# A change to a kernel

A Trainium2 kernel in Tile. Each change is traced through the code before it is run; then its result is given, and at the end why.

## The inputs

From the reference program:

~~~python
D_MODEL = 1024
BATCH = 1
SEQ = 512
DEPTH = 2
MIX_WIDTH = D_MODEL
ATTN_WIDTH = MIX_WIDTH // 2
POOL_WIDTH = MIX_WIDTH - ATTN_WIDTH
HEAD_DIM = 64
N_HEADS = ATTN_WIDTH // HEAD_DIM
N_KV_HEADS = 2
GROUP = N_HEADS // N_KV_HEADS
KV_WIDTH = N_KV_HEADS * HEAD_DIM
WINDOW = 128
BLOCK = 128
ROT_DIM = HEAD_DIM // 4
ROPE_THETA = 500000.0
POOL_WINDOWS = (2, 4, 8, 16)
N_POOL_GROUPS = len(POOL_WINDOWS)
POOL_GROUP_WIDTH = POOL_WIDTH // N_POOL_GROUPS
IN_WIDTH = ATTN_WIDTH + 2 * KV_WIDTH + POOL_WIDTH
D_FF = ((int(np.ceil(8 * D_MODEL / 3)) + 255) // 256) * 256
N_MOD = 6
EPS = 1e-6
NEG_INF = -1e30
DEPTH_2 = 1
HG_HEADS = 8
HG_DK = 128
HG_DV = D_MODEL // HG_HEADS
HG_DIM_K = HG_HEADS * HG_DK
HG_DIM_V = HG_HEADS * HG_DV
RET_HEADS = 4
RET_DK = 256
RET_DV = 256
RET_DIM_K = RET_HEADS * RET_DK
RET_DIM_V = RET_HEADS * RET_DV
ROPE_BASE = 10000.0
MAX_POS_OFFSET = 4096
CHUNK = 64
N_GROUPS = 4
EXPERTS_PER_GROUP = 8
N_EXPERTS = N_GROUPS * EXPERTS_PER_GROUP
def setup_inputs(seed=0):
    out = dict(first_inputs(seed))
    for name, value in second_inputs(seed + 1).items():
        if name != "x":
            out[name + "_2"] = value
    return out
def setup_inputs(seed=0):
    import zlib
    import numpy as np
    out = dict(_drawn_inputs(seed))
    spreads = {}
    factors = {'sinks': 2.987, 'b_group_2': 4.411, 'b_router_2': 2.768}
    for name, (base, spread) in spreads.items():
        noise = np.random.default_rng([zlib.crc32(name.encode()), seed]).standard_normal(out[name].shape)
        drawn = base * np.exp(spread * noise) if base else spread * noise
        out[name] = __import__('jax').numpy.asarray(drawn.astype(out[name].dtype))
    for name, factor in factors.items():
        out[name] = (out[name] * factor).astype(out[name].dtype)
    return out
~~~

## The kernel

This version passes the check below. Parts that the changes do not touch are left out, as marked.

~~~python
import math
from contextlib import ExitStack, contextmanager
import numpy as np
import concourse.bacc as bacc
import concourse.bass as bass
import concourse.tile as tile
from concourse import mybir
from concourse.bass_utils import run_bass_kernel_spmd
F32 = mybir.dt.float32
F32R = mybir.dt.float32r
BF16 = mybir.dt.bfloat16
I32 = mybir.dt.int32
U32 = mybir.dt.uint32
AF = mybir.ActivationFunctionType
OP = mybir.AluOpType
AX = mybir.AxisListType
PSUM = bass.MemoryType.PSUM
S = 512
D = 1024
KB = 8
# ... lines 21 to 25 left out
KE = 3
# ... lines 27 to 34 left out
def consts():
# ... lines 36 to 38 left out
    col = np.zeros((128, 1), np.float32)
# ... lines 40 to 58 left out
    return np.ascontiguousarray(np.concatenate([CONSTS[n] for n in CONST_COLS], axis=1))
class K:
# ... lines 61 to 63 left out
        self.sp = ctx.enter_context(tc.tile_pool(name="small", bufs=1))
# ... lines 65 to 70 left out
    def phase(self, name, side="left", **tags):
        with self.tc.tile_pool(name=name, bufs=1, side=side, reuse_waits="tile") as pool:
            for t, b in tags.items():
                self.tags[t] = (pool, b)
            old, self.ph = getattr(self, "ph", None), pool
            yield
            self.ph = old
            for t in tags:
                del self.tags[t]
    def blk(self, tag, dt=F32, name="b", shape=(128, 512)):
        self.n += 1
        pool, bufs = self.tags[tag]
        return pool.tile(list(shape), dt, tag=tag, bufs=bufs, name=f"{name}{self.n}")
# ... lines 84 to 86 left out
    def ps(self, name="ps", tag="acc"):
        self.n += 1
        return self.pp.tile([128, 512], F32, tag=tag, bufs=self.PS[tag], name=f"{name}{self.n}")
    def small(self, shape, tag, dt=F32, bufs=2):
        self.n += 1
        return self.sp.tile(shape, dt, tag=tag, bufs=bufs, name=f"{tag}{self.n}")
    def raw(self):
        return self.blk("raw", F32, "raw", (128, 2048))
    def split_into(self, hi, lo, src, parts=1, low=None):
        nc = self.nc
        low = low or nc.vector
        w = src.shape[-1] // parts
        for i in range(parts):
            s = slice(i * w, (i + 1) * w)
# ... lines 101 to 106 stand in the diff
        r = self.raw()
        for dst, src in aps(r):
# ... lines 109 to 116 stand in the diff
                lv = lo.rearrange("p (k h c) -> p k h c", k=nk, h=2)
            else:
                rv = r[:, :nk * 256].rearrange("p (k b c) -> p b k c", k=nk, b=2)[:, b]
                hv = hi.rearrange("p (k c) -> p k c", k=nk)
                lv = lo.rearrange("p (k c) -> p k c", k=nk)
            n = nk // self.parts
            for k in (slice(i, i + n) for i in range(0, nk, n)):
                nc.scalar.activation(hv[:, k], rv[:, k], AF.Copy)
# ... lines 125 to 146 left out
        self.ident = self.c["ident"]
# ... lines 148 to 150 left out
        nc.vector.tensor_scalar(self.rot, self.ident, 0.0, None, op0=OP.mult)
# ... lines 152 to 158 left out
    def vecs(self, name, rows, defer=False):
# ... lines 160 to 176 left out
    def sincos(self, pos, inv, nm, tag="U"):
# ... lines 178 to 183 left out
        nc.sync.dma_start(pi, bass.AP(tensor=pos.tensor, offset=pos.offset, ap=[[0, 128], [1, 512]]))
# ... lines 185 to 198 left out
    def load_x(self, gs=(0, 1), sq=None):
# ... lines 200 to 202 left out
        for g in gs:
# ... lines 204 to 206 left out
            for b in range(2 if sq is not None else 0):
                for i in range(2):
                    nc.scalar.activation(self.blk("U", F32, "sq"), r[:, b * 1024 + i * 512:b * 1024 + i * 512 + 512], AF.Square,
                                         accum_out=sq[:, 2 * g + b, i:i + 1])
# ... lines 211 to 222 left out
    def mod_steps(self, l, c0, n, bias, out, after, pe=True):
        nc, A = self.nc, self.A
        st = {}
# ... lines 226 to 261 left out
    def mod_groups(self, v, mod, gs):
        nc, A = self.nc, self.A
        def group(g):
            p = self.ps("mod", "mod")
            src = A["ada_w"][0].rearrange("(k p) (h n) -> p k h n", p=128, n=D)[:, :, 0:2, g * 256:g * 256 + 256]
# ... lines 267 to 298 left out
        p = self.ps("st", "t")
# ... lines 300 to 340 left out
        S, B, C = (a[:, hs] for a in self.acc)
        w = hs.stop - hs.start
        tmp = lambda n: self.blk("TL" if n == "xf" else "TH", F32, n)[:, :w]
# ... lines 344 to 354 left out
        nc.scalar.activation(d, F, AF.Square, scale=gg[:, m:m + 1])
# ... lines 356 to 359 left out
        hs = slice(h * 256, h * 256 + 256)
# ... lines 361 to 401 left out
    def gemm_cols(self, W, H, nk, mcols, out, half=None, ks=None):
        wh, wl = W[mcols]
        hs = slice(0, 512) if half is None else slice(half * 256, half * 256 + 256)
# ... lines 405 to 445 left out
    def std_slab(self, src, k0, nk, c0, ncol=256):
# ... lines 447 to 453 left out
        nc.scalar.activation(t, p, AF.Identity, bias=bias)
# ... lines 455 to 485 left out
        hi, lo = MX[4 + g] = self.pair("G")
        nc.scalar.activation(hi, p, AF.Copy, scale=sc)
        nc.vector.scalar_tensor_tensor(lo, p, sc, hi.bitcast(F32), op0=OP.mult, op1=OP.subtract)
        yield
    def attend(self, l, b0, q, kp, vp, MX, fill):
# ... lines 491 to 501 left out
        for i in range(N + 4):
# ... lines 503 to 546 left out
            if a:
# ... lines 548 to 551 left out
                nm = a["nm"] = self.small([128, 2], "nm", bufs=4)
# ... lines 553 to 566 left out
                        nc.gpsimd.tensor_tensor(v, v, sm[:, 1:2].to_broadcast([128, b["nk"]]), op=OP.mult)
# ... lines 568 to 581 left out
        W = self.std_slab(w_in, 0, 8, 512)
# ... lines 583 to 586 left out
    def layer(self, l, P, v, H, nxt, W=None):
# ... lines 588 to 603 left out
        def part(W, i, p, half=None, ks=None):
            self.gemm_cols(W, H, 8, i, p, half=half, ks=ks)
        W, W0 = W or self.in_slabs(l)
# ... lines 607 to 616 left out
        for nm, lst in (("k", kp), ("v", vp)):
# ... lines 618 to 625 left out
        part(W, 0, pst[0], half=1, ks=late)
# ... lines 627 to 629 left out
        W1 = self.q_slab(w_in, 1)
        self.low = ()
        part(W, 1, pst[1], half=1, ks=late)
        next(rk)
        tv = evac(pst[1], 53, "TA")
        part(W0, 0, pst[2], half=1, ks=late)
# ... lines 636 to 646 left out
        part(W0, 1, pst[3], half=1, ks=late)
# ... lines 648 to 667 left out
        part(Wu[0], 0, pu[0], ks=range(0, 4))
# ... lines 669 to 699 left out
        W = []
# ... lines 701 to 705 left out
        H = self.out_phase(W, MX, 8, None, True, P["gg_m"], P["gs_f"], P["sh_f"])
        F = None
        k0 = 0
        for nk in (6, 8, 8):
            G = []
            for j in range(k0 // 2, (k0 + nk) // 2):
# ... lines 712 to 719 left out
                pgu = [(self.ps("pg"), self.ps("pu")) for b in range(2)]
# ... lines 721 to 726 left out
                for b in range(2):
                    h, ks = (1, range(KE, 8)) if j == 0 else (None, range(8))
# ... lines 729 to 743 left out
    def out_phase(self, slabs, G, nk, F, final, gg, gs=None, sh=None):
# ... lines 745 to 750 left out
        H = None
        for m, h in order:
# ... lines 753 to 756 left out
            hs = slice(0, 512) if h is None else slice(h * 256, h * 256 + 256)
            if F is None:
                nc.scalar.activation(newF[m][:, hs], p[:, hs], AF.Copy)
            else:
                nc.vector.tensor_tensor(newF[m][:, hs], newF[m][:, hs], p[:, hs], op=OP.add)
            if final:
                self.stats(newF[m][:, hs], m, hs, gg, gs is not None)
                if m == 7:
                    H = H or self.newH()
# ... lines 766 to 772 stand in the diff
        self.nsink = []
        for l in range(2):
            t = self.ph.tile([128, 8], F32, name=f"sink{l}")
            s = A["sinks"][l]
            nc.sync.dma_start(t, bass.AP(tensor=s.tensor, offset=s.offset, ap=[[0, 128], [1, 8]]))
            nc.vector.tensor_scalar(t, t, -1.0, None, op0=OP.mult)
            self.nsink.append(t)
    def block1(self):
# ... lines 781 to 783 left out
        P0, st = self.mod_params(0, v0)
# ... lines 785 to 789 left out
        H = self.newH()
        for g, f in enumerate(st[0]):
            f()
            if g == WG:
                W = self.in_slabs(0)
# ... lines 795 to 799 left out
        H = self.layer(0, P0, v0, H, (P1["gs_m"], P1["sh_m"]), W)
# ... lines 801 to 804 left out
ALPHA = 2.0 ** 0.25
# ... lines 806 to 811 left out
    return np.ascontiguousarray(np.concatenate(m, axis=1).astype(np.float32))
# ... lines 813 to 824 left out
class K2(K):
    B2 = dict(O=16, M=8)
    HG = dict(KS=2, QP=2, X=2, Y=2, TA=1, TB=2, TH=2, TL=2, AD=1, q=2, T=2, sg=2)
    RT = dict(QK=8, V=4, A=8, sg=2, T=5, D=1)
    def half_slab(self, src, c0):
        nc = self.nc
        r = self.raw()
        nc.sync.dma_start(r[:, :1024].rearrange("p (k m) -> p k m", k=8),
                          src.rearrange("(k p) m -> p k m", p=128)[:, :, c0:c0 + 128])
# ... lines 834 to 841 stand in the diff
        nc.sync.dma_start(r.rearrange("p (k m) -> p k m", k=8),
                          src.rearrange("(k p) m -> p k m", p=128)[:, :, c0:c0 + 256])
        rv = r.rearrange("p (k m b) -> p b k m", k=8, b=2)
        out = []
        for b in range(2):
            hi, lo = self.pair_w(1024)
            hv, lv = (w.rearrange("p (k m) -> p k m", k=8) for w in (hi, lo))
            nc.scalar.activation(hv, rv[:, b], AF.Copy)
            nc.vector.tensor_tensor(lv, rv[:, b], hv.bitcast(F32), op=OP.subtract)
# ... lines 851 to 880 left out
    def head_norm(self, po, sg, g, n, O):
# ... lines 882 to 889 left out
        st, r = self.ps("st", tag="t"), sq[0]
        nc.tensor.matmul(st, lhsT=self.ones[:, 0:1].to_broadcast([128, 128]), rhs=r, start=True, stop=True)
        nc.scalar.activation(r, st, AF.Sqrt, bias=self.eps, scale=1.0 / n)
# ... lines 893 to 901 left out
        nc.scalar.activation(out, p, AF.Tanh, scale=0.5)
# ... lines 903 to 925 left out
        return bass.AP(tensor=t.tensor, offset=t.offset, ap=[list(t.ap[0]), [2 * h, n // (2 * h)], [n + h, 2], [1, h]])
# ... lines 927 to 929 left out
        return bass.AP(tensor=t.tensor, offset=t.offset + seg * m + 1,
                       ap=[list(t.ap[0]), [2, m // 2], [m - 1, 2], [0, h]])
    def hg_head(self, j, KS, QP, TOT, q, V, sg, gcol, O):
        nc = self.nc
        vc = slice((j % 2) * 128, (j % 2) * 128 + 128)
        def copies(h):
            X, Y = self.blk("X", F32, "X"), self.blk("Y", F32, "Y")
# ... lines 937 to 939 left out
        def update(h, TOT):
# ... lines 941 to 948 left out
            src = bass.AP(tensor=TOT.tensor, offset=TOT.offset, ap=[list(TOT.ap[0]), [2, 3 * m // 2], [1, 2]])
# ... lines 950 to 953 left out
        X, Y = copies(1)
# ... lines 955 to 964 left out
        for li, h in enumerate(LEVELS):
# ... lines 966 to 970 left out
            if h < 64:
                X, Y = copies(2 * h)
# ... lines 973 to 1008 left out
    def hgrn(self, H, O, v2):
# ... lines 1010 to 1012 left out
        V = None
        self.pace = 2.25
        for j in range(8):
# ... lines 1016 to 1037 left out
            if j % 2 == 0:
                W = self.full_slab(w, O_HI + c0)
                V = self.pair_v("M")
# ... lines 1041 to 1048 left out
    def branch(self, H, O, wb, og, M, first, MH=None):
        nc, A = self.nc, self.A
        G = {}
        def gates(j):
            W = self.std_slab(A["w_in_2"], 0, 8, og + 256 * j)
# ... lines 1054 to 1061 left out
        for j in range(4):
            if j + ahead < 4:
                gates(j + ahead)
            W = self.std_slab(wb, 0, 8, 256 * j)
# ... lines 1066 to 1110 left out
    def retention(self, H, O, v2):
        nc, A = self.nc, self.A
        w = A["w_in_2"]
        for j in range(4):
# ... lines 1115 to 1119 left out
            for off in (O_RQ, O_RK):
                W = self.eo_slab(w, off + c0)
# ... lines 1122 to 1126 left out
            AP = [self.pair("A") for _ in range(4)]
            self.side.append(self.ret_scores(pairs[0], pairs[1], Dt, AP))
            self.pace = 4
            W = self.full_slab(w, O_RV + c0)
            V = self.pair_v("V")
            self.gemm_tok(H, W, V)
            W = self.std_slab(w, 0, 8, O_RG + c0)
# ... lines 1134 to 1142 left out
    def mixer(self, H):
# ... lines 1144 to 1146 left out
        with self.phase("b2", side="right", **self.B2):
# ... lines 1148 to 1150 left out
            with self.phase("hg", side="right", **self.HG):
# ... lines 1152 to 1156 left out
                M = self.branch(H, O, A["w_branch_hg_2"], O_GA, None, True)
# ... lines 1158 to 1170 left out
DRAM = bass.MemoryType.DRAM
NE = 32
NX = 32
NL = 40
OOB = 8192.0
NS = 2
SOLO, HALF = 4, 20
UNITS = [(r, 1) for r in range(SOLO)] + [(r, 2) for r in range(SOLO, HALF, 2)] + [(r, 4) for r in range(HALF, NE, 4)]
# ... lines 1179 to 1193 stand in the diff
    return np.ascontiguousarray(np.concatenate([iota, tri, v, p, row, order[:, None]], axis=1).astype(np.float32))
class K3(K2):
    def router_setup(self):
        nc, A = self.nc, self.A
        T = lambda name, *s: self.mxp.tile([128, *s], F32, name=name)
        r = lambda n: A[n].rearrange("(m p) -> m p", p=128)
        self.ph = self.mxp
        gb = self.vecs("lnv", [(8, [(0, 128, r("ln1_g_2"))]), (8, [(0, 128, r("ln1_b_2"))])])
        wr, self.gw = T("wr", KB, NL), T("gw", KB, NL)
# ... lines 1203 to 1216 left out
        rows = self.small([1, 2 * NL], "srow", bufs=1)
# ... lines 1218 to 1237 left out
    def mix_out(self, H, MH):
        nc, A = self.nc, self.A
        W = [self.std_slab(A["w_out_2"], 0, 8, 256 * j) for j in range(4)]
        self.XU = self.keep.tile([128, 4, D], F32, name="xu")
        self.st = self.keep.tile([128, 4, 5, 6], F32, name="bn1")
# ... lines 1243 to 1255 left out
    def logits(self):
        nc, v = self.nc, self.nc.vector
        T = lambda name, *s: self.ph.tile([128, *s], F32, name=name)
# ... lines 1259 to 1269 left out
        L = T("L", 4, NL)
# ... lines 1271 to 1285 left out
    def route(self, L):
        nc, v = self.nc, self.nc.vector
        T = lambda name, *s, dt=F32: self.ph.tile([128, *s], dt, name=name)
        iota, val = self.cm[:, 0:128], self.cm[:, 256:264]
        gm, em = T("gm", 4, 8), T("em", 4, 8)
# ... lines 1291 to 1308 left out
        OH, M = self.keep.tile([128, 8, NE], F32, name="OH"), T("Mb", 4, NE, dt=BF16)
# ... lines 1310 to 1320 left out
                                 start=(c == cs[0]), stop=(c == cs[-1]))
        for c in range(4):
            m = nc.tensor.matmul(pk[0:NE, 0:1], lhsT=M[:, c, :], rhs=self.onesb[:, 0:1], start=(c == 0), stop=(c == 3))
        self.warm(m, 8)
# ... lines 1325 to 1331 stand in the diff
        xu = self.XU.rearrange("s b (p k) -> s b k p", k=8)
        def pick(t, g):
            for b in range(4):
                for i in range(4):
                    nc.tensor.matmul(t[:, i * 128:(i + 1) * 128], lhsT=xu[:, b, 4 * g + i, :], rhs=S[:, b, :],
                                         start=(b == 0 and i == 0), stop=(b == 3 and i == 3))
        X = self.x_parts(pick)
        C = self.keep.tile([128, 5, NE], F32, name="C")
        with self.tc.issue_after(last.ins):
# ... lines 1341 to 1364 left out
            Q, tmp, pos, pi, uf, lane = T("Q", 4, NE), T("tmp", 8, NE), T("pos", 8), T("pi", 8, dt=I32), T("uf", 8), T("lane", 8)
# ... lines 1366 to 1373 left out
            v.tensor_scalar(pi, pi, 7, None, op0=OP.arith_shift_right)
            v.tensor_copy(uf, pi)
            v.scalar_tensor_tensor(lane, uf, -128.0, pos, op0=OP.mult, op1=OP.add)
            R, V, V0 = T("R", 8, 128, dt=F32R), T("V", 8, NT, dt=F32R), T("V0", 8, NT)
            v.tensor_tensor(V0, iota[:, None, 0:NT].to_broadcast([128, 8, NT]), uf[:, :, None].to_broadcast([128, 8, NT]),
                            op=OP.is_equal)
            v.tensor_tensor(V, V0, val[:, :, None].to_broadcast([128, 8, NT]), op=OP.mult)
            v.tensor_tensor(R, iota[:, None, :].to_broadcast([128, 8, 128]), lane[:, :, None].to_broadcast([128, 8, 128]),
# ... lines 1382 to 1404 stand in the diff
        ex, z, d, r = T("ex", 4, 4), T("z", 4), T("dd", 4), T("rr", 4)
        v.tensor_tensor(ex, L[:, :, 0:4], gm[:, :, 0:1].to_broadcast([128, 4, 4]), op=OP.subtract)
        v.tensor_tensor(d, em[:, :, 1], em[:, :, 0], op=OP.subtract)
        nc.scalar.activation(ex, ex, AF.Exp)
        nc.scalar.activation(d, d, AF.Exp)
        nc.scalar.activation(self.small([128, 1], "sq"), d[:, 0:1], AF.Silu)
        v.reduce_sum(z, ex, axis=AX.X)
        v.reciprocal(z, z)
        W = self.wts = self.keep.tile([128, 4, 2], F32, name="wts")
        v.tensor_scalar(r, d, 1.0, None, op0=OP.add)
# ... lines 1415 to 1444 stand in the diff
        v.tensor_tensor(ov, cnt, cap, op=OP.subtract)
        yield
        v.tensor_scalar(nx, ov, 0.0, None, op0=OP.is_gt)
        for th in (128.0, 256.0, 384.0):
# ... lines 1449 to 1452 left out
        while s < NE:
# ... lines 1454 to 1459 left out
        Cx, tmp, rk, ob, bl, ge = T("Cx", 4, NE), T("tmx", 8, NE), T("rk", 8), T("ob", 8), T("bl", 8), T("ge", 8)
# ... lines 1461 to 1466 left out
        v.reduce_sum(rk, tmp, axis=AX.X)
        v.tensor_tensor(tmp, OH, ovb[:, None, :].to_broadcast([128, 8, NE]), op=OP.mult)
        v.reduce_sum(ob, tmp, axis=AX.X)
        yield
        v.tensor_scalar(ge, rk, 0.0, None, op0=OP.is_ge)
        v.tensor_scalar(bl, rk, 128.0, None, op0=OP.is_ge)
        for th in (256.0, 384.0):
            v.scalar_tensor_tensor(bl, rk, th, bl, op0=OP.is_ge, op1=OP.add)
        yield
# ... lines 1476 to 1489 stand in the diff
        v.tensor_tensor(xe, io, ovb[:, None, :].to_broadcast([128, NX, NE]), op=OP.is_ge)
        v.tensor_tensor(xb, io, inc[:, None, :].to_broadcast([128, NX, NE]), op=OP.is_lt)
        yield
        v.tensor_tensor(xe, xe, xb, op=OP.mult)
        v.tensor_tensor(xe, xe, iota[:, None, 0:NE].to_broadcast([128, NX, NE]), op=OP.mult)
        v.reduce_sum(xo, xe, axis=AX.X)
        self.xtab = self.keep.tile([128, NX + 1], I32, name="xtab")
        v.tensor_copy(self.xtab[:, 0:NX], xo)
        v.tensor_copy(self.xtab[:, NX:NX + 1], inc[:, NE - 1:NE])
    def row_load(self, ts, names):
        for t, n in zip(ts, names):
            src = self.A[n]
            self.nc.sync.dma_start(t, bass.AP(tensor=src.tensor, offset=src.offset, ap=[[0, 128], [1, D]]))
    def norm1(self):
        nc = self.nc
        for t in range(4):
            x = self.XU[:, t, :]
            nc.scalar.activation(x, x, AF.Identity, scale=self.lr[:, t:t + 1], bias=self.nmr[:, t:t + 1])
            nc.sync.dma_start(self.xs[t * 128:(t + 1) * 128, :], x)
    def moe_setup(self):
# ... lines 1510 to 1516 stand in the diff
        self.cm = k.tile([128, 298], F32, name="cm")
        nc.scalar.dma_start(self.cm, A["cmoe"])
        self.g8 = k.tile([128, 16], F32, name="g8")
        for i, n in enumerate(("ln1_g_2", "ln1_b_2")):
            nc.scalar.dma_start(self.g8[:, 8 * i:8 * i + 8], A[n].rearrange("(p k) -> p k", k=8))
        self.tri, self.onesb = (k.tile([128, 128], BF16, name=n) for n in ("tri", "onesb"))
        nc.vector.tensor_copy(self.tri, self.cm[:, 128:256])
# ... lines 1524 to 1557 stand in the diff
            return slice(r, r + 1)
        if r not in self.ev:
            self.ev[r] = self.nc.values_load(
                self.eid[0:1, r:r + 1], engines=(mybir.EngineType.SP,), min_val=0, max_val=NE - 1,
                skip_runtime_bounds_check_because="the table is a permutation of the experts")
        return bass.ds(self.ev[r], 1)
    def w_load(self, k, r):
        u, w, s, j = k
# ... lines 1566 to 1589 stand in the diff
    def weight(self, u, w):
        ks = [(u, w, s, j) for s in range(2) for j in range(UNITS[u][1])]
        self.prefetch(self.seq.index(ks[-1]) + 1)
        return lambda s, j: self.wp[u, w, s, j]
    def gather(self, xg, col):
        return self.nc.gpsimd.indirect_dma_start(out=xg, out_offset=None, in_=self.xs[:, :],
                                                 in_offset=bass.IndirectOffsetOnAxis(ap=col, axis=0),
# ... lines 1597 to 1609 stand in the diff
        v = xg.rearrange("s (p k) -> s k p", k=8)
        def fill(t, g):
            for i in range(4):
                self.nc.tensor.transpose(t[:, i * 128:(i + 1) * 128], v[:, 4 * g + i, :], self.ident)
        return self.x_parts(fill)
    def rowmm(self, out, X, k, W, first, last):
# ... lines 1616 to 1645 stand in the diff
        for k in range(4):
            for i in range(2):
# ... lines 1648 to 1664 stand in the diff
            n = ORDER[i + 1] if i + 1 < NU else None
            if i + 2 < NU:
                self.gather(XG[i % 2], col(self.tok, i + 2))
            if n is not None:
# ... lines 1669 to 1767 stand in the diff
            v.tensor_tensor(s[:, 2:3], s[:, 0:1], s[:, 1:2], op=OP.add)
            v.tensor_scalar(s[:, 2:3], s[:, 2:3], -1.0 / D, None, op0=OP.mult)
            nc.scalar.activation(y1, y0, AF.Square, bias=s[:, 2:3], accum_out=s[:, 3:4])
        def norm(t):
            y0, y1 = ys[t]
            s = st[t]
            nc.scalar.activation(s[:, 4:5], s[:, 3:4], AF.Sqrt, bias=self.lneps, scale=1.0 / D)
# ... lines 1775 to 1784 left out
            for i in range(2):
                c = slice(i * 512, (i + 1) * 512)
                v.scalar_tensor_tensor(y0[:, c], y0[:, c], s[:, 4:5], b[:, c], op0=OP.mult, op1=OP.add)
                nc.sync.dma_start(out[t * 128:(t + 1) * 128, c], y0[:, c])
        self.stages(4, total, spread, norm)
    def moe(self, H, MH, out):
        with self.phase("rb", side="right", rawb=6):
# ... lines 1792 to 1798 stand in the diff
                with self.phase("rt"):
# ... lines 1800 to 1807 stand in the diff
            with self.phase("b1", side="right", **self.B1):
                H = self.block1()
            MH = self.mixer(H)
            self.moe(H, MH, out)
INPUTS = ["x", "c", "positions", "ada_w", "ada_b", "w_in", "b_in", "sinks", "pool_w", "pool_scale", "w_out", "w_gate",
          "w_up", "w_down", "g_pre_mix", "g_post_mix", "g_pre_ffn", "g_post_ffn", "positions_2", "w_in_2",
          "hg_lb_logits_2", "hg_norm_g_2", "ret_norm_g_2", "w_branch_hg_2", "w_branch_ret_2", "w_out_2", "ln1_g_2",
          "ln1_b_2", "w_group_2", "b_group_2", "w_router_2", "b_router_2", "w1_2", "w3_2", "w2_2", "ln2_g_2",
# ... lines 1816 to 1831 left out
~~~

## The check

Each version is built for the chip and then run in the instruction-level simulator with its race detector on. The run must end, and the outputs must be finite and agree with the reference within bounds. A version can fail by a data race, a semaphore race, a deadlock, NaN or inf, wrong values, a read of memory that it has not written, or a refusal by the build. The simulator fills memory that was never written with NaN and refuses most reads of bytes that still belong to an earlier tile. Tile gives a tile its slot at its first write; tiles of one tag take their slots in the order in which the code first writes them, while other ready work may be reordered; a deadlock over slots is found when the kernel is built.

## Change 1, to the kernel above

~~~diff
--- before.py
+++ after.py
@@ -101,6 +101,9 @@
             nc.scalar.activation(hi[:, s], src[:, s], AF.Copy)
             last = low.tensor_tensor(lo[:, s], src[:, s], hi[:, s].bitcast(F32), op=OP.subtract)
         return last
+    def pair_w(self, n):
+        w = self.blk("w", F32R, "w", (128, 2048))
+        return w[:, 0:n], w[:, 1024:1024 + n]
     def slab(self, aps, nk=8, swap=False):
         nc = self.nc
         self.tick(self.rate)
@@ -109,8 +112,7 @@
             nc.sync.dma_start(dst, src)
         out = []
         for b in range(2):
-            hi = self.blk("whi", F32R, "whi", (128, nk * 128))
-            lo = self.blk("wlo", F32R, "wlo", (128, nk * 128))
+            hi, lo = self.pair_w(nk * 128)
             if swap:
                 rv = r[:, :nk * 256].rearrange("p (k h b c) -> p b k h c", k=nk, h=2, b=2)[:, b]
                 hv = hi.rearrange("p (k h c) -> p k h c", k=nk, h=2)
@@ -766,7 +768,7 @@
                     self.norms(h, newF, gg, gs, sh, H)
         return H or newF
     B1 = dict(G=16, Q=12, U=4, TH=4, TL=4, TA=2, TB=1)
-    W1 = dict(raw=3, whi=4, wlo=4)
+    W1 = dict(raw=3, w=4)
     def tables(self):
         nc, A = self.nc, self.A
         self.sn1, self.cs1 = self.sincos(A["positions"], self.c["inv1"], "r1")
@@ -834,8 +836,6 @@
         w = self.pair_w(1024)
         self.split_into(w[0], w[1], r[:, :1024])
         return [w]
-    def pair_w(self, n):
-        return self.blk("whi", F32R, "whi", (128, n)), self.blk("wlo", F32R, "wlo", (128, n))
     def eo_slab(self, src, c0):
         nc = self.nc
         r = self.raw()
@@ -1179,15 +1179,15 @@
 NU, NT = len(UNITS), 16
 ORDER = (0, 1, 12, 2, 13, 3, 4, 5, 6, 7, 8, 9, 10, 11, 14)
 ULAST = ORDER[-1]
-QOV, QGB = 5, 7
-SLOTS = dict(b=6, r=3, w=4, h=4)
+QOV = 5
+SLOTS = dict(b=6, r=3, w=4, m=2)
 def const_moe():
     p = np.arange(128)[:, None]
     j = np.arange(128)[None, :]
     iota = np.broadcast_to(j, (128, 128))
     tri = (p < j)
     t = np.arange(4)[None, :, None] * 128 + p[:, :, None]
-    v = (2 * t + np.arange(2)[None, None, :] + 1).reshape(128, 8)
+    v = np.broadcast_to(t + 1, (128, 4, 2)).reshape(128, 8)
     e = np.arange(128)
     order = np.where(e < NE, NE - 1 - e, 0) + 65536 * np.maximum(NS - e, 0)
     row = np.broadcast_to(order[None, :NE], (128, NE))
@@ -1325,7 +1325,7 @@
         pc = p[:, :5 * NE].rearrange("p (b e) -> p b e", b=5)
         v.tensor_tensor(nv.rearrange("p (b k) -> p b k", k=2), nv.rearrange("p (b k) -> p b k", k=2),
                         pc[:, 0:4, 0:1].to_broadcast([128, 4, 2]), op=OP.add)
-        S = self.blk("y", F32, "pick", (128, 4, 128))
+        S = self.blk("H", F32, "pick", (128, 4, 128))
         for b in range(4):
             v.tensor_scalar(S[:, b], iota, nv[:, 2 * b:2 * b + 1], None, op0=OP.is_equal)
             last = v.scalar_tensor_tensor(S[:, b], iota, nv[:, 2 * b + 1:2 * b + 2], S[:, b], op0=OP.is_equal, op1=OP.add)
@@ -1382,23 +1382,41 @@
                             op=OP.is_equal)
         ga = self.product(X, 0, 0, self.ps("ga", "mod"))
         with self.tc.issue_after(self.xlast.ins), self.tc.issue_after(self.plast.ins):
-            self.tab, self.tok = self.table(R, V, NT, "m")
-            self.weights(L, gm, em, V0, R)
-        tk, self.tk4 = T("tk", 1), self.keep.tile([128, 4], F32, name="tk4")
-        v.tensor_copy(tk, self.tok[:, ULAST:ULAST + 1])
-        v.tensor_scalar(self.tk4, self.cm[:, 0:4], -128.0, tk, op0=OP.mult, op1=OP.add)
+            self.tok, self.tokf = self.table(R, V, NT, "m")
+            self.ws = self.weights(L, gm, em, V0, R)
+            self.scale_x()
         return X, ga, OH, C
     def table(self, R, V, n, nm):
         nc, v = self.nc, self.nc.vector
         p = self.ps("tb", "t")
         for i in range(8):
             nc.tensor.matmul(p[:, :n], lhsT=R[:, i, :], rhs=V[:, i, :], start=(i == 0), stop=(i == 7))
-        tz = self.small([128, n], "tz")
-        tab, tok = (self.keep.tile([128, n], I32, name=x + nm) for x in ("tab", "tok"))
+        tz, tok, tokf = self.small([128, n], "tz"), self.keep.tile([128, n], I32, name="tok" + nm), self.keep.tile([128, n], F32, name="tf" + nm)
         v.tensor_scalar(tz, p[:, :n], 0.0, OOB, op0=OP.is_equal, op1=OP.mult)
-        v.scalar_tensor_tensor(tab, p[:, :n], -1.0, tz, op0=OP.add, op1=OP.add)
-        v.tensor_scalar(tok, tab, 1, None, op0=OP.arith_shift_right)
-        return tab, tok
+        v.scalar_tensor_tensor(tok, p[:, :n], -1.0, tz, op0=OP.add, op1=OP.add)
+        v.tensor_copy(tokf, tok)
+        return tok, tokf
+    def slot_weights(self, V0, R, n, nm):
+        nc, v = self.nc, self.nc.vector
+        w = self.ph.tile([128, 8, n], F32, name="wv" + nm)
+        V = self.ph.tile([128, 8, 2, n], F32R, name="wV" + nm)
+        h, l = V[:, :, 0, :], V[:, :, 1, :]
+        v.tensor_tensor(w, V0, self.wts.rearrange("p b k -> p (b k)")[:, :, None].to_broadcast([128, 8, n]), op=OP.mult)
+        v.tensor_copy(h, w)
+        v.tensor_tensor(l, w, h.bitcast(F32), op=OP.subtract)
+        p = self.ps("sw", "t")
+        for i in range(8):
+            nc.tensor.matmul(p[:, 0:2 * n], lhsT=R[:, i, :], rhs=V[:, i].rearrange("p a b -> p (a b)"), start=(i == 0), stop=(i == 7))
+        ws = self.keep.tile([128, n], F32, name="ws" + nm)
+        v.tensor_copy(ws, p[:, 0:n])
+        v.tensor_tensor(ws, ws, p[:, n:2 * n], op=OP.add)
+        return ws
+    def scale_x(self):
+        gb = [self.part(self.wp["r", "ln1_g_2", "ln1_b_2"], c, D) for c in (0, D)]
+        for t in range(4):
+            x = self.XU[:, t, :]
+            self.nc.vector.scalar_tensor_tensor(x, x, ALPHA, gb[0], op0=OP.mult, op1=OP.mult)
+            self.nc.vector.scalar_tensor_tensor(x, gb[1], ALPHA, x, op0=OP.mult, op1=OP.add)
     def weights(self, L, gm, em, V0, R):
         nc, v = self.nc, self.nc.vector
         T = lambda name, *s: self.ph.tile([128, *s], F32, name=name)
@@ -1415,30 +1433,10 @@
         v.reciprocal(r, r)
         v.tensor_tensor(W[:, :, 0], z, r, op=OP.mult)
         v.tensor_tensor(W[:, :, 1], W[:, :, 0], d, op=OP.mult)
-        w = T("wv", 8)
-        V = self.ph.tile([128, 8, 2], F32R, name="wV")
-        h, l = V[:, :, 0], V[:, :, 1]
-        v.tensor_tensor(w, V0[:, :, ULAST], W.rearrange("p b k -> p (b k)"), op=OP.mult)
-        v.tensor_copy(h, w)
-        v.tensor_tensor(l, w, h.bitcast(F32), op=OP.subtract)
-        p = self.ps("sw", "t")
-        for i in range(8):
-            nc.tensor.matmul(p[:, 0:2], lhsT=R[:, i, :], rhs=V[:, i, :], start=(i == 0), stop=(i == 7))
-        self.ws = self.keep.tile([128, 1], F32, name="ws")
-        v.tensor_copy(self.ws, p[:, 0:1])
-        v.tensor_tensor(self.ws, self.ws, p[:, 1:2], op=OP.add)
+        return self.slot_weights(V0, R, NT, "m")
     def extra(self, OH, C):
         v = self.nc.vector
-        st = [None, 512]
-        def T(name, *s, dt=F32):
-            n = math.prod(s)
-            if n > 512:
-                return self.blk("y", dt, name, (128, *s))
-            if st[1] + n > 512:
-                st[:] = [self.blk("Y", F32, "ex"), 0]
-            t = st[0][:, st[1]:st[1] + n]
-            st[1] += n
-            return t.rearrange("p (a b) -> p a b", b=s[-1]) if len(s) == 2 else t
+        T = lambda name, *s, dt=F32: self.ph.tile([128, *s], dt, name=name)
         iota, val, cnt = self.cm[:, 0:128], self.cm[:, 256:264], C[:, 4, :]
         OHb = OH.rearrange("p (b k) e -> p b k e", k=2)
         cap, (ov, nx, t0, inc, ovb) = self.cap, (T(n, NE) for n in ("ov", "nx", "t0", "inc", "ovb"))
@@ -1476,14 +1474,15 @@
         v.scalar_tensor_tensor(rk, bl, -128.0, rk, op0=OP.mult, op1=OP.add)
         v.tensor_tensor(ob, ob, bl, op=OP.add)
         yield
-        ob1, V, R = T("Vx", 8, NX), self.blk("Y", F32R, "Vx")[:, :8 * NX].rearrange("p (a b) -> p a b", b=NX), T("Rx", 8, 128, dt=F32R)
+        ob1, V, R = T("obx", 8, NX), T("Vx", 8, NX, dt=F32R), T("Rx", 8, 128, dt=F32R)
         v.tensor_tensor(ob1, iota[:, None, 0:NX].to_broadcast([128, 8, NX]), ob[:, :, None].to_broadcast([128, 8, NX]),
                         op=OP.is_equal)
-        v.tensor_tensor(ge, ge, val, op=OP.mult)
-        v.tensor_tensor(V, ob1, ge[:, :, None].to_broadcast([128, 8, NX]), op=OP.mult)
+        v.tensor_tensor(ob1, ob1, ge[:, :, None].to_broadcast([128, 8, NX]), op=OP.mult)
+        v.tensor_tensor(V, ob1, val[:, :, None].to_broadcast([128, 8, NX]), op=OP.mult)
         v.tensor_tensor(R, iota[:, None, :].to_broadcast([128, 8, 128]), rk[:, :, None].to_broadcast([128, 8, 128]),
                         op=OP.is_equal)
-        self.xtab2, self.xtok = self.table(R, V, NX, "x")
+        self.xtok, self.xtokf = self.table(R, V, NX, "x")
+        self.xws = self.slot_weights(ob1, R, NX, "x")
         yield
         xe, xb, xo = T("xe", NX, NE), T("xb", NX, NE), T("xo", NX)
         io = iota[:, 0:NX, None].to_broadcast([128, NX, NE])
@@ -1510,7 +1509,6 @@
         nc, A = self.nc, self.A
         dram = self.ctx.enter_context(self.tc.tile_pool(name="dram", bufs=1, space=DRAM))
         self.xs = dram.tile([512, D], F32, name="xs")
-        self.yb = dram.tile([1024, D], F32, name="yb")
         k = self.keep
         self.lneps = k.tile([128, 1], F32, name="lneps")
         nc.vector.memset(self.lneps, LN_EPS)
@@ -1524,34 +1522,24 @@
         nc.vector.memset(self.onesb, 1.0)
         seq = lambda u, w: [(u, w, s, j) for s in range(2) for j in range(UNITS[u][1])]
         self.seq = sum((seq(u, w) for u, w in ((0, 0), (0, 1), (1, 0), (0, 2), (1, 1), (1, 2))), [])
+        self.seq.append(("r", "ln1_g_2", "ln1_b_2"))
+        self.static = len(self.seq)
         for i, u in enumerate(ORDER):
             n = ORDER[i + 1] if i + 1 < NU else None
             if n is None:
-                self.seq += [("y", t) for t in range(4)] + [("r", "ln2_g_2", "ln2_b_2")]
+                self.seq.append(("r", "ln2_g_2", "ln2_b_2"))
             for k, w in ((n, 0), (u, 2), (n, 1)):
                 if k is not None and k >= NS:
                     self.seq += seq(k, w)
-            if i == QGB:
-                self.seq.append(("r", "ln1_g_2", "ln1_b_2"))
         self.slots = sum(([k] * n for k, n in SLOTS.items()), [])
-        self.wp, self.nld, self.nslot, self.ev = {}, 0, 0, {}
-    def slot(self, whole=False):
-        n = len(self.slots)
-        while whole and self.slots[self.nslot % n] == "h":
-            self.nslot += 1
-        k = self.slots[self.nslot % n]
-        self.nslot += 1
-        if k == "b":
-            return [self.blk("rawb", F32, "rawb", (128, 2048))]
-        if k == "r":
-            return [self.raw()]
-        if k == "w":
-            return [self.blk("whi", F32, "rw", (128, 1024)), self.blk("wlo", F32, "rw", (128, 1024))]
-        return [self.blk("H", F32, "rw") for _ in range(4)]
+        self.wp, self.nld, self.ev = {}, 0, {}
+    TAGS = dict(b="rawb", r="raw", w="w", m="m", n="n")
+    def slot(self):
+        self.slots.append(self.slots.pop(0))
+        return self.blk(self.TAGS[self.slots[-1]], F32, "ew", (128, 2048))
     @staticmethod
     def part(r, o, n=512):
-        w = 2048 // len(r)
-        return r[o // w][:, o % w:o % w + n]
+        return r[:, o:o + n]
     def expert(self, u, j):
         r = UNITS[u][0] + j
         if r < NS:
@@ -1566,24 +1554,14 @@
         rows = 2 if w == 2 else 4
         src = self.A[("w1_2", "w3_2", "w2_2")[w]][self.expert(u, j)].rearrange("o a b -> (o a) b")
         v = src.rearrange("(p k) f -> p k f", k=2 * rows)[:, s * rows:(s + 1) * rows, :]
-        n = rows // len(r)
-        for i, t in enumerate(r):
-            if n:
-                self.nc.sync.dma_start(t.rearrange("p (k f) -> p k f", k=n), v[:, i * n:(i + 1) * n, :])
-            else:
-                c = i % 2 * 512
-                self.nc.sync.dma_start(t, v[:, i // 2, c:c + 512])
+        self.nc.sync.dma_start(r.rearrange("p (k f) -> p k f", k=rows), v)
     def prefetch(self, n=None):
-        n = 12 if n is None else min(n, len(self.seq))
-        yv = self.yb.rearrange("(t k) d -> t k d", k=2)
+        n = self.static if n is None else min(n, len(self.seq))
         while self.nld < n:
             k = self.seq[self.nld]
-            r = self.wp[k] = self.slot(isinstance(k[0], str))
+            r = self.wp[k] = self.slot()
             if k[0] == "r":
                 self.row_load((self.part(r, 0, D), self.part(r, D, D)), k[1:])
-            elif k[0] == "y":
-                for i in range(2):
-                    self.nc.sync.dma_start(self.part(r, i * D, D), yv[k[1] * 128:(k[1] + 1) * 128, i, :])
             else:
                 self.w_load(k, r)
             self.nld += 1
@@ -1597,13 +1575,14 @@
                                                  bounds_check=511, oob_is_err=False)
     def x_parts(self, fill):
         nc = self.nc
-        X = self.blk("XT", F32, "x", (128, 1024))
+        X = []
         for g in range(2):
             t = self.ps("xt", "t")
+            X.append(self.blk("H", F32, "x"))
             fill(t, g)
             for i in range(4):
                 k = 4 * g + i
-                self.xlast = nc.scalar.activation(X[:, k * 128:(k + 1) * 128], t[:, i * 128:(i + 1) * 128], AF.Identity,
+                self.xlast = nc.scalar.activation(X[g][:, i * 128:(i + 1) * 128], t[:, i * 128:(i + 1) * 128], AF.Identity,
                                                   scale=self.g8[:, k:k + 1], bias=self.g8[:, 8 + k:9 + k])
         return X
     def x_transpose(self, xg):
@@ -1616,30 +1595,30 @@
         n = 128 // len(W)
         for j, w in enumerate(W):
             kw = {} if n == 128 else dict(tile_position=(0, n * j))
-            self.plast = self.nc.tensor.matmul(out[n * j:n * j + n, :], lhsT=X[:, k * 128 + n * j:k * 128 + n * j + n], rhs=w,
+            self.plast = self.nc.tensor.matmul(out[n * j:n * j + n, :], lhsT=X[k // 4][:, k % 4 * 128 + n * j:k % 4 * 128 + n * j + n], rhs=w,
                                                start=first, stop=last, **kw)
-    def product(self, X, u, m, p=None):
+    def product(self, X, u, m, p=None, ks=range(KB)):
         p = p or self.ps("gu")
         w = self.weight(u, m)
-        for k in range(KB):
+        for k in ks:
             W = [self.part(w(k // 4, j), k % 4 * 512) for j in range(UNITS[u][1])]
             self.rowmm(p, X, k, W, k == 0, k == KB - 1)
         return p
     def hidden(self, g, u):
         nc = self.nc
-        h = self.blk("hs", F32, "hs")
+        h = self.blk("H", F32, "hs")
         nc.scalar.activation(h, g, AF.Silu)
         nc.vector.tensor_tensor(h, h, u, op=OP.mult)
         return h
-    def h_transpose(self, h):
+    def h_transpose(self, h, tag="HT"):
         nc = self.nc
         t = self.ps("ht", "t")
         v = h.rearrange("s (p k) -> s k p", k=4)
         for k in range(4):
             self.hlast = nc.tensor.transpose(t[:, k * 128:(k + 1) * 128], v[:, k, :], self.ident)
-        HT = self.blk("HT", F32, "hT")
+        HT = self.blk(tag, F32, "hT")
         nc.scalar.activation(HT, t, AF.Copy)
-        return HT
+        return [HT]
     def down(self, h, u):
         ps = [self.ps("yp"), self.ps("yp")]
         w = self.weight(u, 2)
@@ -1648,17 +1627,34 @@
                 W = [self.part(w(k // 2, j), k % 2 * D + i * 512) for j in range(UNITS[u][1])]
                 self.rowmm(ps[i], h, k, W, k == 0, k == 3)
         return ps
-    def evict(self, ps):
-        y = self.blk("y", F32, "y", (128, D))
-        self.nc.scalar.activation(y[:, 0:512], ps[0], AF.Copy)
-        self.nc.vector.tensor_copy(y[:, 512:], ps[1])
-        return y
-    def scatter(self, y, col):
-        self.nc.gpsimd.indirect_dma_start(out=self.yb[:, :], out_offset=bass.IndirectOffsetOnAxis(ap=col, axis=0),
-                                          in_=y, in_offset=None, bounds_check=1023, oob_is_err=False)
+    def weighted(self, ps, ws, tf):
+        nc, v = self.nc, self.nc.vector
+        Y = []
+        for p in ps:
+            hi, lo = self.blk("H", F32R, "yh"), self.blk("H", F32R, "yl")
+            nc.scalar.activation(hi, p, AF.Copy, scale=ws)
+            v.scalar_tensor_tensor(lo, p, ws, hi.bitcast(F32), op0=OP.mult, op1=OP.subtract)
+            Y.append((hi, lo))
+        tk = self.small([128, 4], "tk4")
+        v.tensor_scalar(tk, self.cm[:, 0:4], -128.0, tf, op0=OP.mult, op1=OP.add)
+        sel = self.blk("H", F32R, "sel", (128, 4, 128))
+        v.tensor_tensor(sel, self.cm[:, None, 0:128].to_broadcast([128, 4, 128]), tk[:, :, None].to_broadcast([128, 4, 128]),
+                        op=OP.is_equal)
+        return Y, sel
+    def combine(self, Y, sel, t, i, accum=None):
+        p = self.ps("yc", "t")
+        for j in range(2):
+            self.nc.tensor.matmul(p, lhsT=sel[:, t, :], rhs=Y[i][j], start=(j == 0), stop=(j == 1))
+        x = self.XU[:, t, i * 512:(i + 1) * 512]
+        if accum is None:
+            self.nc.vector.tensor_tensor(x, p, x, op=OP.add)
+        else:
+            self.nc.vector.scalar_tensor_tensor(x, p, 1.0, x, op0=OP.mult, op1=OP.add, accum_out=accum)
     def experts(self, X, ga, later, out):
         nc, XG = self.nc, self.XG
         col = lambda t, i: t[:, ORDER[i]:ORDER[i] + 1]
+        sub, hT = ExitStack(), None
+        sub.enter_context(self.phase("rx"))
         self.gather(XG[1], col(self.tok, 1))
         h = self.hidden(ga, self.product(X, 0, 1))
         for i, u in enumerate(ORDER):
@@ -1669,99 +1665,75 @@
                 X = self.x_transpose(XG[(i + 1) % 2])
                 if i != 1:
                     g = self.product(X, n, 0)
-            hT = self.h_transpose(h)
-            ps = self.down(hT, u)
+            ps = self.down(hT or self.h_transpose(h), u)
+            hT = None
             if i == 1:
                 g = self.product(X, n, 0)
-            if i == QGB:
-                k = "r", "ln1_g_2", "ln1_b_2"
-                self.prefetch(self.seq.index(k) + 1)
-                gb = [self.part(self.wp[k], c, D) for c in (0, D)]
-                for t in range(4):
-                    x = self.XU[:, t, :]
-                    nc.vector.scalar_tensor_tensor(x, x, ALPHA, gb[0], op0=OP.mult, op1=OP.mult)
-                    nc.vector.scalar_tensor_tensor(x, gb[1], ALPHA, x, op0=OP.mult, op1=OP.add)
+            y = self.weighted(ps, col(self.ws, i), col(self.tokf, i))
             if n is None:
-                self.finish(self.evict(ps), out)
+                self.finish(y, out)
                 break
-            self.scatter(self.evict(ps), col(self.tab, i))
-            if i == 0:
-                z = self.blk("y", F32, "z", (128, D))
-                nc.gpsimd.memset(z, 0.0)
-                self.scatter(z, col(self.tab, NU - 1))
-            h = self.hidden(g, self.product(X, n, 1))
-            for _ in range(4):
-                next(later, None)
+            p = self.product(X, n, 1, None, range(0, 4))
+            for t in range(4):
+                for j in range(2):
+                    self.combine(*y, t, j)
+            h = self.hidden(g, self.product(X, n, 1, p, range(4, KB)))
+            if i < 2:
+                for _ in range(8 if i == 0 else 99):
+                    next(later, None)
+            if i == 1:
+                sub.close()
+                sub.enter_context(self.phase("m2", n=2))
+                self.slots[:0] = ["n", "n"]
             if i == QOV:
                 self.prefetch(self.nld + len(self.slots) - 1)
-                for _ in later:
-                    pass
-                self.overflow()
-    def overflow(self):
+                hT = self.h_transpose(h)
+                self.overflow(XG[(i + 1) % 2])
+        sub.close()
+    def overflow(self, xg):
         nc = self.nc
         nv = nc.values_load(self.xtab[0:1, NX:NX + 1], min_val=0, max_val=NX)
         with self.tc.For_i(0, nv, 1) as i:
             ev = nc.values_load(self.xtab[0:1, bass.ds(i, 1)], min_val=0, max_val=NE - 1)
             cols = []
-            for t in (self.xtok, self.xtab2):
-                c = self.small([128, 1], "xc", I32)
+            for t, dt in ((self.xtok, I32), (self.xtokf, F32), (self.xws, F32)):
+                c = self.small([128, 1], "xc" + str(len(cols)), dt, 1)
                 nc.vector.tensor_copy(c, t[:, bass.ds(i, 1)])
                 cols.append(c)
-            xg = self.blk("y", F32, "xg", (128, D))
             nc.gpsimd.memset(xg, 0.0)
             self.gather(xg, cols[0])
             X = self.x_transpose(xg)
             def wx(j):
                 src = self.A[("w1_2", "w3_2", "w2_2")[j]][bass.ds(ev, 1)].rearrange("o a b -> (o a) b")
-                rows = 1 if j == 2 else 2
-                v = src.rearrange("(p k) f -> p k f", k=4 * rows)
-                for s in range(4):
-                    r = self.blk("y", F32, "xw", (128, D))
-                    nc.sync.dma_start(r.rearrange("p (k f) -> p k f", k=rows), v[:, s * rows:(s + 1) * rows, :])
+                v = src.rearrange("(p k) f -> p k f", k=4 if j == 2 else KB)
+                for k in range(KB):
+                    r = self.blk("H", F32, "xw")
+                    nc.sync.dma_start(r, v[:, k // 2, k % 2 * 512:k % 2 * 512 + 512] if j == 2 else v[:, k, :])
                     yield r
             pg = []
             for j in range(2):
                 p = self.ps("gu")
-                for s, r in enumerate(wx(j)):
-                    for a in range(2):
-                        self.rowmm(p, X, 2 * s + a, [r[:, a * 512:a * 512 + 512]], s + a == 0, s + a == 4)
+                for k, r in enumerate(wx(j)):
+                    self.rowmm(p, X, k, [r], k == 0, k == KB - 1)
                 pg.append(p)
-            h = self.h_transpose(self.hidden(*pg))
+            h = self.h_transpose(self.hidden(*pg), "H")
             ps = [self.ps("yp"), self.ps("yp")]
-            for s, r in enumerate(wx(2)):
-                for a in range(2):
-                    self.rowmm(ps[a], h, s, [r[:, a * 512:a * 512 + 512]], s == 0, s == 3)
-            self.scatter(self.evict(ps), cols[1])
+            for k, r in enumerate(wx(2)):
+                self.rowmm(ps[k % 2], h, k // 2, [r], k < 2, k > 5)
+            y = self.weighted(ps, cols[2], cols[1])
+            for t in range(4):
+                for j in range(2):
+                    self.combine(*y, t, j)
     def finish(self, y, out):
         nc, v = self.nc, self.nc.vector
         g, b = (self.part(self.wp["r", "ln2_g_2", "ln2_b_2"], c, D) for c in (0, D))
-        ys = [[self.part(self.wp["y", t], c, D) for c in (0, D)] for t in range(4)]
-        dw = self.blk("hs", F32, "dw", (128, 4, 128))
-        nc.gpsimd.tensor_tensor(dw, self.ident[:, None, :].to_broadcast([128, 4, 128]),
-                                self.wts[:, :, 1:2].to_broadcast([128, 4, 128]), op=OP.mult)
-        sel = self.blk("hs", F32R, "sel", (128, 4, 128))
-        v.tensor_tensor(sel, self.cm[:, None, 0:128].to_broadcast([128, 4, 128]),
-                        self.tk4[:, :, None].to_broadcast([128, 4, 128]), op=OP.is_equal)
-        Y, st = [], {}
-        for i in range(2):
-            c = slice(i * 512, (i + 1) * 512)
-            hi, lo = self.blk("Y", F32R, "yh"), self.blk("Y", F32R, "yl")
-            nc.scalar.activation(hi, y[:, c], AF.Copy, scale=self.ws)
-            v.scalar_tensor_tensor(lo, y[:, c], self.ws, hi.bitcast(F32), op0=OP.mult, op1=OP.subtract)
-            Y.append((hi, lo))
-        for t, (r, _) in enumerate(ys):
-            nc.vector.scalar_tensor_tensor(r, r, self.wts[:, t, 0:1], self.XU[:, t, :], op0=OP.mult, op1=OP.add)
+        tmp = [self.slot() for _ in range(2)]
+        ys = [(self.XU[:, t, :], self.part(tmp[t // 2], t % 2 * D, D)) for t in range(4)]
+        st = {}
         def total(t):
-            y0, y1 = ys[t]
             st[t] = self.small([128, 6], "lst", bufs=4)
             for i in range(2):
-                c = slice(i * 512, (i + 1) * 512)
-                p = self.ps("yc")
-                nc.tensor.matmul(p, lhsT=dw[:, t, :], rhs=y1[:, c], start=True, stop=False)
-                for j in range(2):
-                    nc.tensor.matmul(p, lhsT=sel[:, t, :], rhs=Y[i][j], start=False, stop=(j == 1))
-                v.scalar_tensor_tensor(y0[:, c], p, 1.0, y0[:, c], op0=OP.mult, op1=OP.add,
-                                       accum_out=st[t][:, i:i + 1])
+                self.combine(*y, t, i, st[t][:, i:i + 1])
         def spread(t):
             y0, y1 = ys[t]
             s = st[t]
@@ -1792,7 +1764,7 @@
             self.moe_setup()
             self.mix_out(H, MH)
             self.mx.close()
-            with self.phase("mo", XT=2, y=3):
+            with self.phase("mo", m=2, HT=1):
                 self.XG = [self.ph.tile([128, D], F32, name=f"xg{i}") for i in range(2)]
                 for x in self.XG:
                     self.nc.gpsimd.memset(x, 0.0)
@@ -1800,8 +1772,7 @@
                     L = self.logits()
                     self.norm1()
                     X, ga, *x = self.route(L)
-                with self.phase("mp", HT=2, hs=2, Y=4):
-                    self.experts(X, ga, self.extra(*x), out)
+                self.experts(X, ga, self.extra(*x), out)
     def run(self, out, ctx):
         self.load_consts()
         with self.phase("w1", **self.W1), ExitStack() as self.ctx, self.phase("hh", side="right", H=16):
~~~

### Trace

1. Inventory in diff order.
 - `pair_w` moves to `K`: one `w` tile (128, 2048), hi in columns 0:n, lo in 1024:1024+n. `W1` becomes `raw=3, w=4`.
 - `SLOTS` becomes b6 r3 w4 m2, `QGB` goes, and the table value becomes `t + 1`.
 - The pick tile moves to tag `H`.
 - `table` returns I32 `tok` and F32 `tokf`. `slot_weights` gives all columns, and `scale_x` moves into `route`.
 - `extra` draws from phase `rx`. `yb`, `evict`, `scatter` and the `y` loads go.
 - `slot`, `part` and `prefetch` use whole tiles. X becomes two `H` tiles, `hs` moves to `H`, and HT becomes a list with one slot.
 - `weighted` and `combine` are new: one-hot matmuls into `t` banks, added into `XU`.
 - `overflow` uses an `XG` buffer and `H` weights. `finish` works in `XU` and two scratch slots.
 - Phases become `mo` with m=2, HT=1, then `rx`, then `m2` with n=2.

2. Does the joined `w` tile overlap or shrink? hi is 0:1024 and lo is 1024:2048 at nk = 8, and a smaller nk leaves a gap. The old tags cost 4·4 KiB + 4·4 KiB = 32 KiB; the new one costs 4·8 KiB = 32 KiB. Each half is written before its matmul by `nc.scalar.activation(hv...)` and the subtract. The number of live pairs stays four. No overlap.

3. Which slots does the static prefetch take? The six pairs give 12 keys of two tiles' worth per matrix, and the row key makes `self.static` 13. The first 13 entries of `slots` are b×6, r×3, w×4, so `m` is not touched before phase `mo` opens. It takes the fourth `w` tile, which the old 12 left free. Could a later slab starve? `slab`, `half_slab` and `eo_slab` each start with `self.raw()`, and all three raws were already taken by keys 7 to 9, so no such slab can follow the prefetch. The bare `prefetch()` call is in left-out lines; its default argument is its only printed sign.

4. Does the sequence match use? First trips: i=0 uses (1,0), (0,2), (1,1). i=1 uses (1,2), (12,0), (12,1), since `if i != 1` delays the product; the appended keys are (12,0), (12,1). i=2 uses (2,0), (12,2), (2,1), the order appended. Last: the row key, then (14,2). A four-expert matrix is 8 tiles, below 15 or 17 slots. At the end the row tile, 8 weight tiles and 2 scratch tiles make 11 of 17. At `QOV` everything loaded up to (4,1) has been consumed, and 17 − 1 = 16 tiles are fetched ahead. Every tile's predecessor in its tag is used before the new one is needed.

5. Can tag `H` (16 slots) lock? A normal trip takes X 2, Y 4, sel 1, h 1, and the previous h is live: 9 at most. Before the overflow loop, `hT = self.h_transpose(h)` moves h to HT, and X has been used by both halves of the product, so all 16 are free. Inside, X 2 plus 16 `xw` is 18 tiles, more than 16. Would `xw` 15 wait on X[1], which its own matmul still reads? Slots come from the free pool, and `xw` 0 to 7 are consumed by the first product, so free slots exist. Closed, and it would not close under strict rotation.

6. Is HT with one slot safe? `hT` lives through the loop, whose own transpose goes to `"H"`. Trip 6 takes `hT or ...`, then sets `hT = None`; the list is truthy. The next HT write is trip 7, after `down`.

7. XG parity. Trip 5 gathers XG[1] for position 7 and transposes XG[0] for position 6. The overflow gets XG[(5+1)%2] = XG[0], whose transpose was traced earlier. Trip 6 transposes XG[1] and gathers into XG[0]. Rows skipped by `bounds_check=511` keep finite older bytes, since both tiles were memset.

8. Do the values agree? val = token + 1, so tok = p − 1; an empty slot gives −1 + 8192 = 8191. The gather skips it. In `sel`, 8191 − 128·3 = 7807 matches no column 0 to 127, so stale rows add nothing, and `ws` is 0 there. For token 300, tk is 300, 172, 44, −84, so only t=2 matches, column 44. `sel[:, t, :]` as lhsT sends slot rows to token rows. hi + lo restores the weighted value. Extras: `ob1` is multiplied by `ge` before `slot_weights`, so unwanted assignments carry no weight. The `wts` order (b k) matches the eight groups.

9. `XU` order. `norm1` writes it and copies to `xs`; `pick` reads it on PE; `scale_x` overwrites it; `combine` adds. All are accesses to one tile in that program order, so dependency tracking orders them. Each expert's contribution is added once: positions 0 to 13 in the loop, the overflow in its loop, position 14 in `finish`. ALPHA is applied once.

10. Legality. `combine` has one PSUM tensor input, which the Trainium skill's PSUM page permits. sel and Y are both F32R. Before `finish`, the expert trips and `overflow` call `nc.gpsimd` only for the gathers into XG and its memsets. The half-done product in `p` stays open while `combine` writes another tag's bank, so no `first_mm` clears its bits. acc tiles live: g, two yp, p, as before. `slot_weights` writes at most 64 columns of a bank.

11. Phase lifetime. `extra` starts at i=0, after `phase("rx")` sets `self.ph`; its results go to `self.keep`. At i=1, 99 steps exhaust it, then `sub.close()` and `m2` open. XG and HT sit in `mo`. `break` still reaches the last `sub.close()`.

12. Space. Old `mo`+`mp`: 28,672 + 16,384 = 45,056 bytes. New `mo` is 16,384 + 2,048 + 8,192 = 26,624. `rx` is 640 + 512 + 1,024 + 128 + 1,024 + 1,024 + 4,096 + 1,024 + 2,048 + 8,192 + 128 = 19,840, plus any left-out tile. That is 46,464, a growth of about 1.4 KiB; `m2` gives 43,008. Phase `rt` sits on 2 KiB less than before. The full total cannot be formed, since constants and `keep` are partly left out.

13. `finish`: `tmp[t // 2]` with offset 0 or 1024 gives four disjoint scratch halves, first written by the Square activation. `lst` columns 0 and 1 are written by `accum_out` before `spread` sums them.

14. Weighing. No fault stands in the printed lines. The riskiest new access is the in-loop use of 18 `H` tiles, closed by free-pool allocation once the first eight weights are consumed. Remaining doubts are the 1.4 KiB growth and the unseen prefetch call. The forecast is a pass.

Verdict before the run: it passes the check (chance of passing: 77 in 100).

### Result

The version passed the check. It also gave the right result on a Trainium2 chip.

## Why change 1 passed

A near version deadlocked:

~~~text
DeadlockException: Deadlock detected!
Tile x2832_17146 (needed by I-17109, BassTileLoopBlock from kernel.py::1695) is waiting for a slot of tag 'H' of pool 'hh' (bufs=16); only 1 of that tag's slots is held (by hs2811_17048), but this control-flow block can't start until as many are free as its body uses.
If the tiles on a line above must be live at the same time, raise bufs= for their tag or give some of them another tag.
  line 1798, in kernel: with tile.TileContext(nc) as tc:
~~~

From that version to this one:

~~~diff
--- before.py
+++ after.py
@@ -1611,5 +1611,5 @@
         nc.vector.tensor_tensor(h, h, u, op=OP.mult)
         return h
-    def h_transpose(self, h):
+    def h_transpose(self, h, tag="HT"):
         nc = self.nc
         t = self.ps("ht", "t")
@@ -1617,5 +1617,5 @@
         for k in range(4):
             self.hlast = nc.tensor.transpose(t[:, k * 128:(k + 1) * 128], v[:, k, :], self.ident)
-        HT = self.blk("H", F32, "hT")
+        HT = self.blk(tag, F32, "hT")
         nc.scalar.activation(HT, t, AF.Copy)
         return [HT]
@@ -1654,5 +1654,5 @@
         nc, XG = self.nc, self.XG
         col = lambda t, i: t[:, ORDER[i]:ORDER[i] + 1]
-        sub = ExitStack()
+        sub, hT = ExitStack(), None
         sub.enter_context(self.phase("rx"))
         self.gather(XG[1], col(self.tok, 1))
@@ -1666,6 +1666,6 @@
                 if i != 1:
                     g = self.product(X, n, 0)
-            hT = self.h_transpose(h)
-            ps = self.down(hT, u)
+            ps = self.down(hT or self.h_transpose(h), u)
+            hT = None
             if i == 1:
                 g = self.product(X, n, 0)
@@ -1688,4 +1688,5 @@
             if i == QOV:
                 self.prefetch(self.nld + len(self.slots) - 1)
+                hT = self.h_transpose(h)
                 self.overflow(XG[(i + 1) % 2])
         sub.close()
@@ -1716,5 +1717,5 @@
                     self.rowmm(p, X, k, [r], k == 0, k == KB - 1)
                 pg.append(p)
-            h = self.h_transpose(self.hidden(*pg))
+            h = self.h_transpose(self.hidden(*pg), "H")
             ps = [self.ps("yp"), self.ps("yp")]
             for k, r in enumerate(wx(2)):
@@ -1764,5 +1765,5 @@
             self.mix_out(H, MH)
             self.mx.close()
-            with self.phase("mo", m=2):
+            with self.phase("mo", m=2, HT=1):
                 self.XG = [self.ph.tile([128, D], F32, name=f"xg{i}") for i in range(2)]
                 for x in self.XG:
~~~

The easiest place to break is the entry to `self.tc.For_i(0, nv, 1)` in `overflow`. Apart from the persistent `xg`, the four tiles from `self.small` and the PSUM tiles, the body draws everything from tag `H`: X 2, `xw` 24, `hs` 1, hT 1, `yh`/`yl` 4, `sel` 1. That is 33 tiles over 16 slots, so the body can use all 16. The message states the rule: the block "can't start until as many are free as its body uses".

At `i == QOV`, `self.hidden(...)` has just written `h` in `H`, and the next trip still needs it. In the near version `h` was transposed only after the loop, so `hs2811_17048` stayed live. One held slot left 15, and `x2832_17146`, likely the first X tile of the body, waited for ever.

Here `hT = self.h_transpose(h)` runs before `self.overflow(...)` and writes its copy to tag `HT`, held by `mo` with `HT=1`. The last reader of `h` is then ahead of the loop. X, Y and `sel` have also had their last readers in `product` and `combine`. The next trip takes `hT or self.h_transpose(h)`, so nothing reads the released tile. The body's own transpose is given `"H"`, so it does not ask for the single `HT` slot, which is live across the loop.

The trace in hindsight. The forecast was right. Step 5 decided it: "moves h to HT ... all 16 are free", with step 6 on the single `HT` slot. The recounts hold: 13 static keys, 45,056 against 46,464 bytes, 7807, and XG[0].

Step 5 checked the free count without stating the loop-entry rule. Step 14 therefore ranked slot reuse inside the body above entry to it. Step 5's 18 tiles cover only the first two products; the whole body takes 33.

Steps 3, 10 and 12 rested partly on left-out lines: the place of the `prefetch()` call, the accumulator bank count, and the full space total. The pass settles those for this build.

To carry over. When a runtime Tile loop draws more tiles from a tag than the tag has slots, count the tiles of that tag written before the loop, not used in its body, and read after it; move each to another tag or read it for the last time before the loop, or raise `bufs=` for the tag or give some of the tiles another tag, as the message says, until the body's tiles and the held ones fit the tag's slots together, since by the message the block starts only with its slots free.
